# A change to a kernel

A Trainium2 kernel in raw Bass. Each change is traced through the code before it is run; then its result is given, and at the end why.

## The inputs

From the reference program:

~~~python
D_MODEL = 1024
BATCH = 1
SEQ = 256
DEPTH = 2
HEAD_DIM = 64
FOX_HEADS = 4
SB_HEADS = 4
MLA_HEADS = 4
MLA_Q_RANK = 256
MLA_KV_RANK = 128
MLA_NOPE_DIM = 64
MLA_ROPE_DIM = 32
MLA_V_DIM = 128
ROPE_THETA = 10000.0
BLOCK_Q = 128
FOX_W = FOX_HEADS * HEAD_DIM
SB_W = SB_HEADS * HEAD_DIM
MLA_W = MLA_HEADS * MLA_V_DIM
MIX_W = FOX_W + SB_W + MLA_W
IN_SPLITS = (FOX_W, FOX_W, FOX_W, FOX_HEADS, SB_W, SB_W, SB_W, MLA_Q_RANK, MLA_KV_RANK, MLA_ROPE_DIM)
IN_W = sum(IN_SPLITS)
PEER_HEADS = 8
PEER_NKEYS = 128
PEER_EXPERTS = PEER_NKEYS * PEER_NKEYS
PEER_QDIM = 128
PEER_TOPK = 16
TOKEN_CHUNK = 128
PLE_DIM = 256
EPS = 1e-6
kernel_name = "hymba_fox_stickbreak_mla_peer_trunk"
_drawn_inputs = setup_inputs
def setup_inputs(seed: int = 0) -> dict:
    key = jax.random.key(seed)
    ks = jax.random.split(key, 24)
    f32 = jnp.float32
    def normal(k, shape, scale):
        return jax.random.normal(k, shape, f32) * scale
    def gain(k, shape):
        return 1.0 + 0.02 * jax.random.normal(k, shape, f32)
    return {
        "x": normal(ks[0], (BATCH, SEQ, D_MODEL), 1.0),
        "p": normal(ks[1], (DEPTH, BATCH, SEQ, PLE_DIM), 1.0),
        "positions": jnp.broadcast_to(jnp.arange(SEQ, dtype=jnp.int32), (BATCH, SEQ)),
        "norm_mix_g": gain(ks[2], (DEPTH, D_MODEL)),
        "w_in": normal(ks[3], (DEPTH, D_MODEL, IN_W), D_MODEL ** -0.5),
        "b_forget": jax.random.uniform(ks[4], (DEPTH, FOX_HEADS), f32, 1.0, 5.0),
        "mla_q_norm_g": gain(ks[5], (DEPTH, MLA_Q_RANK)),
        "w_uq": normal(ks[6], (DEPTH, MLA_Q_RANK, MLA_HEADS * (MLA_NOPE_DIM + MLA_ROPE_DIM)), MLA_Q_RANK ** -0.5),
        "mla_kv_norm_g": gain(ks[7], (DEPTH, MLA_KV_RANK)),
        "w_ukv": normal(ks[8], (DEPTH, MLA_KV_RANK, MLA_HEADS * (MLA_NOPE_DIM + MLA_V_DIM)), MLA_KV_RANK ** -0.5),
        "mix_out_norm_g": gain(ks[9], (DEPTH, MIX_W)),
        "w_o": normal(ks[10], (DEPTH, MIX_W, D_MODEL), MIX_W ** -0.5),
        "norm_ffn_g": gain(ks[11], (DEPTH, D_MODEL)),
        "peer_w_query": normal(ks[12], (DEPTH, D_MODEL, PEER_HEADS * PEER_QDIM), D_MODEL ** -0.5),
        "peer_sub_keys": normal(ks[13], (DEPTH, PEER_HEADS, 2, PEER_NKEYS, PEER_QDIM // 2), (PEER_QDIM // 2) ** -0.5),
        "peer_u": normal(ks[14], (DEPTH, PEER_EXPERTS, D_MODEL), D_MODEL ** -0.5),
        "peer_v": normal(ks[15], (DEPTH, PEER_EXPERTS, D_MODEL), PEER_HEADS ** -0.5),
        "w_ple": normal(ks[16], (DEPTH, PLE_DIM, D_MODEL), PLE_DIM ** -0.5),
        "ple_norm_g": gain(ks[17], (DEPTH, D_MODEL)),
        "w_ple_gate": normal(ks[18], (DEPTH, D_MODEL, D_MODEL), D_MODEL ** -0.5),
        "final_norm_g": gain(ks[19], (D_MODEL,)),
    }
def setup_inputs(seed=0):
    import zlib
    import numpy as np
    out = dict(_drawn_inputs(seed))
    spreads = {}
    factors = {'mla_q_norm_g': 2.987, 'ple_norm_g': 24.427, 'final_norm_g': 8.086}
    for name, (base, spread) in spreads.items():
        noise = np.random.default_rng([zlib.crc32(name.encode()), seed]).standard_normal(out[name].shape)
        drawn = base * np.exp(spread * noise) if base else spread * noise
        out[name] = __import__('jax').numpy.asarray(drawn.astype(out[name].dtype))
    for name, factor in factors.items():
        out[name] = (out[name] * factor).astype(out[name].dtype)
    return out
~~~

## The kernel

This version passes the check below. Parts that the changes do not touch are left out, as marked.

~~~python
from contextlib import ExitStack
import numpy as np
import concourse.bass as bass
from concourse import mybir
ALU = mybir.AluOpType
ACT = mybir.ActivationFunctionType
AX_X = mybir.AxisListType.X
F32 = mybir.dt.float32
I32 = mybir.dt.int32
U32 = mybir.dt.uint32
P = 128
D = 1024
KT = D // P
SEQ, TILES, DEPTH = 256, 2, 2
STEPS = DEPTH * TILES
HEADS, HD = 4, 64
NOPE, ROPE, VD = 64, 32, 128
QK = NOPE + ROPE
QR, KVR = 256, 128
FOX_SCALE, MLA_SCALE = HD ** -0.5, QK ** -0.5
IN_W = 3 * 256 + 4 + 3 * 256 + QR + KVR + ROPE
EPS = 1e-6
PH, NKEY, TOPK = 8, 128, 16
EXPERTS = NKEY * NKEY
PAIRS = PH * TOPK
RING, GROUP = 8, 4
GROUPS = PAIRS // GROUP
# ... lines 28 to 30 left out
C_ID, C_LE, C_GT, C_ONE, C_CAUSAL, C_STRICT, C_SEL, C_FREQ, C_IOTA = 0, 128, 256, 384, 512, 640, 768, 1280, 1296
C_W = 1312
G_MIX, G_Q, G_KV, G_OUT, G_PLE, G_W = 0, 8, 10, 11, 19, 27
IN_LOADS = [("in", k) for k in range(KT)]
REST_LOADS = [("latent", 0)] + [("out", k) for k in range(KT // 2)] + \
             [("query", k) for k in range(KT // 2)] + [("keys", 0)]
EMBED_LOADS = [("ple", 0)] + [("gate", k) for k in range(KT // 2)]
CHUNKS, CHUNK_HEADS = 4, PH // 4
CHUNK_PAIRS = CHUNK_HEADS * TOPK
def layer_tile(s):
    return s // TILES, s % TILES
def weight_order():
    order = [(kind, k, 0) for kind, k in REST_LOADS]
    for w in range(STEPS):
        if w >= 1:
            order += [(kind, k, w - 1) for kind, k in EMBED_LOADS]
        if w + 1 < STEPS:
            order += [(kind, k, w + 1) for kind, k in (IN_LOADS if w >= 1 else []) + REST_LOADS]
    return order + [(kind, k, STEPS - 1) for kind, k in EMBED_LOADS]
class Shares:
    def __init__(self, stream, step, turns):
        self.stream, self.step, self.turns, self.n = stream, step, turns, 0
    def __call__(self):
        a = self.n * GROUPS // self.turns
# ... lines 55 to 64 stand in the diff
        n += (FRONT_TURNS + LEAVE_TURNS if w >= 1 else 0) + REST_TURNS + CHOOSE_TURNS
    return n
def share_out(stream, step, a, b):
    if a % 2 and a < b:
        stream.group(step, a // 2, 1)
        a += 1
    if b - a >= 4:
        stream.loop(step, a // 2, b // 2)
        a = b // 2 * 2
    while a < b:
        stream.group(step, a // 2, a % 2)
        a += 1
class Stream:
    def __init__(self, eng, body):
        self.eng, self.body = eng, body
    def group(self, step, i, half):
        self.body(step, i, half)
    def loop(self, step, lo, hi):
# ... lines 83 to 88 stand in the diff
    def nothing():
        pass
    ahead = parts["ahead"]
    parts["front"](0, ahead)
    parts["leave"](0, ahead)
    parts["rest"](0, ahead)
    parts["choose"](0, 0, ahead)
    parts["leave"](1, nothing)
    for w in range(STEPS):
        parts["begin"](w)
        turn = Shares(stream, w, window_turns(w))
        if w == 0:
# ... lines 101 to 106 stand in the diff
                parts["front"](w + 1, turn)
                parts["leave"](w + 1, turn)
            parts["rest"](w + 1, turn)
            for c in range(CHUNKS):
# ... lines 111 to 116 stand in the diff
    parts["embed"](STEPS - 1, nothing)
    parts["finish"](1)
def trunk(nc, x, p_t, pos, gains, forget_b, ffn_g, final_g, w_in, w_latent, w_out, w_query, keys,
          rows, w_ple, w_gate, consts, out):
    with ExitStack() as ctx:
        def sb(name, shape, dt=F32):
            return ctx.enter_context(nc.sbuf_tensor(name, shape, dt))
        def sem(name):
            return ctx.enter_context(nc.semaphore(name))
        ring = sb("ring", [P, RING, 2 * D])
# ... lines 127 to 129 left out
        hT = sb("hT", [P, KT, P])
# ... lines 131 to 136 left out
        fb = sb("fb", [P, DEPTH, HEADS])
# ... lines 138 to 140 left out
        posi = sb("posi", [P, TILES], I32)
# ... lines 142 to 157 left out
        F8 = sb("F8", [P, HEADS])
        FT = sb("FT", [P, SEQ])
# ... lines 160 to 176 left out
        part_i = sb("part_i", [P, 2, PH, TOPK], U32)
        part_f = sb("part_f", [P, 2, PH, TOPK])
        part_id = sb("part_id", [P, 2, PH, TOPK])
# ... lines 180 to 185 stand in the diff
        diag = sb("diag", [P, RING, P])
        acc = ctx.enter_context(nc.psum_tensor("acc", [P, 2, 512], F32))
        bank = [ctx.enter_context(nc.psum_tensor(f"bank{i}", [P, 512], F32)) for i in range(6)]
        ident = cst[:, C_ID:C_ID + P]
# ... lines 190 to 202 left out
        hT_next = xc[:, 1, :].rearrange("p (k c) -> p k c", k=KT)
        queryT = y[:, :].rearrange("p (h c) -> p h c", h=PH)
        def score(hp):
            hd, half = divmod(hp, 2)
            return bank[4 * half + hd // 4][:, hd % 4 * P:hd % 4 * P + P]
        x_in = [sem(f"x_in{t}") for t in range(TILES)]
        consts_in = sem("consts_in")
        small_in = sem("small_in")
# ... lines 211 to 213 left out
        row_in = [sem(f"row_in{i}") for i in range(RING)]
        dotted = sem("dotted")
        gelued = sem("gelued")
        weighted = sem("weighted")
        diag_ready = sem("diag_ready")
# ... lines 219 to 221 left out
        gate_ready = sem("gate_ready")
        dve_done = sem("dve_done")
        act_done = sem("act_done")
# ... lines 225 to 232 left out
        cum_copied = sem("cum_copied")
        slab_in = [sem(f"slab_in{k}") for k in range(KT)]
# ... lines 235 to 242 left out
        cum_ready = sem("cum_ready")
# ... lines 244 to 266 left out
        sig_ready = sem("sig_ready")
        result_ready = sem("result_ready")
        stored = sem("stored")
        def leave_banks(s):
            return (bank[2], bank[3]) if s == 1 else (bank[0], bank[1])
        order = weight_order()
        block = ctx.enter_context(nc.Block())
        def wait_products(eng, kind, s, last=KT):
            eng.wait_ge(weight_used, 1 + max(n for n, (a, k, b) in enumerate(order) if (a, b) == (kind, s) and k <= last))
        def front_banks(s):
            return [acc[:, 0, :], acc[:, 1, :], acc[:, 0, :], acc[:, 1, :]] if s == 1 else [b[:, :] for b in bank[2:6]]
        def waiter(eng):
            seen = {}
            def next_of(s, n=1):
                seen[s.name] = seen.get(s.name, 0) + n
                eng.wait_ge(s, seen[s.name])
            return next_of
        @block.sync
        def _(sp):
            def load(dst, src, s):
                sp.dma_start(dst, src).then_inc(s, 16)
# ... lines 288 to 299 stand in the diff
                "out": lambda l, k: w_out[l, 2 * k * P:2 * (k + 1) * P, :].rearrange("(a p) n -> p a n", p=P),
                "query": lambda l, k: w_query[l, 2 * k * P:2 * (k + 1) * P, :].rearrange("(a p) n -> p a n", p=P),
                "gate": lambda l, k: w_gate[l, 2 * k * P:2 * (k + 1) * P, :].rearrange("(a p) n -> p a n", p=P),
# ... lines 303 to 305 left out
            for n, (kind, k, s) in enumerate(order):
                if n >= WRING:
                    sp.wait_ge(weight_used, n - WRING + 1)
                src = source[kind](layer_tile(s)[0], k)
# ... lines 310 to 314 left out
                if n == WRING - 1:
                    load(gffn[:], ffn_g.partition_broadcast(P), late_in)
                    load(gfin[:], final_g.partition_broadcast(P), late_in)
                    load(pT[:], p_t.rearrange("(a p) s -> p a s", p=P), late_in)
# ... lines 319 to 323 left out
        def _(pool):
            for n in range(STEPS * PAIRS):
                w, k = divmod(n, PAIRS)
                if k % CHUNK_PAIRS == 0:
                    pool.wait_ge(ids_ready, n // CHUNK_PAIRS + 1)
                if n < RING:
                    pool.wait_ge(slab_used, n + 1)
                else:
                    pool.wait_ge(row_used, n - RING + 1)
                pool.indirect_dma_start(
                    out=ring[:, n % RING, :], out_offset=None, in_=rows,
                    in_offset=bass.IndirectOffsetOnAxis(ap=ids[:, w % 2, k:k + 1], axis=0),
                ).then_inc(row_in[n % RING], 16)
        @block.tensor
        def _(pe):
# ... lines 339 to 341 left out
                n = used[0] + ahead_by
                pe.wait_ge(weight_in[n % WRING], 16 * (n // WRING + 1))
                return wring[:, n % WRING, :]
# ... lines 345 to 351 stand in the diff
                        last = pe.matmul(acc[:, c, :], diag[:, j, :], ring[:, j, D + c * 512:D + c * 512 + 512],
                                         start=False, stop=True, skip_group_check=True)
                    last.then_inc(row_used, 1)
            def begin(w):
                if w == STEPS:
# ... lines 357 to 361 left out
                for c in range(2):
                    pe.matmul(acc[:, c, :], ident, h[:, w % 2, c * 512:c * 512 + 512],
                              start=True, stop=True, skip_group_check=True)
            def turn_rows(src):
                for k in range(KT):
                    last = pe.transpose(bank[k // 4][:, k % 4 * P:k % 4 * P + P], src[:, k * P:(k + 1) * P], ident)
                last.then_inc(turned, 1)
            def project(s, part, k, w, hT_s):
                b = front_banks(s)
                a, z = k == 0, k == KT - 1
# ... lines 372 to 382 left out
            def head_scores(s, qT, kT, width, fox):
                l, t = layer_tile(s)
                for kt in range(t + 1):
                    for hd in range(HEADS):
                        o = bank[kt][:, hd * P:(hd + 1) * P]
                        keys_at = slice(kt * P, (kt + 1) * P)
                        if fox:
                            pe.matmul(o, qT[:, hd, :], kT[:, hd // 2, keys_at], start=True, stop=False)
                            last = pe.matmul(o, cst[:, C_SEL + hd * P:C_SEL + (hd + 1) * P], FT[:, keys_at],
# ... lines 392 to 395 left out
            def turn_probs(s, src):
                l, t = layer_tile(s)
                next_of(probs_ready, HEADS)
                for kt in range(t + 1):
                    for hd in range(HEADS):
                        last = pe.transpose(bank[2 + kt][:, hd * P:(hd + 1) * P], src[:, hd, kt * P:(kt + 1) * P], ident)
                last.then_inc(probs_turned, 1)
            def weigh(s, dst, src, v, width):
                l, t = layer_tile(s)
# ... lines 405 to 409 left out
            def front(s, turn):
# ... lines 411 to 416 left out
                for k in range(KT):
# ... lines 418 to 422 left out
                    project(s, 0, k, w, hT)
                    last = project(s, 1, k, w, hT)
                    if s >= 1:
# ... lines 426 to 450 stand in the diff
            def leave(s, turn):
                l, t = layer_tile(s)
                cum, turned_lat = leave_banks(s)
                next_of(normed)
# ... lines 455 to 461 stand in the diff
                    pe.matmul(cum[:, 0:HEADS], ones, logf[:, 0, :], start=False, stop=True)
                last = pe.matmul(cum[0:HEADS, P:2 * P], logf[:, t, :], tri_le, start=True, stop=(t == 0))
# ... lines 464 to 469 stand in the diff
                next_of(cum_copied)
                if s != 1:
                    next_of(heads_ready, 8)
# ... lines 473 to 483 left out
                for b, src in ((4, qf), (5, kf)):
                    for hd in range(HEADS):
                        last = pe.transpose(bank[b][0:QK, hd * P:(hd + 1) * P], src[:, hd, :], ident)
# ... lines 487 to 518 left out
                for k in range(KT // 2):
                    w = weights()
                    b0, first, stop = ((2, True, True), (4, True, True), (0, True, False), (0, False, True))[k]
                    for a in range(2):
                        for c in range(2):
                            last = pe.matmul(bank[b0 + c][:, :], hT[:, 2 * k + a, :],
# ... lines 525 to 533 stand in the diff
                next_of(hT_ready, 2)
                for k in range(KT // 2):
                    w = weights()
                    for a in range(2):
                        for hd in range(PH):
                            last = pe.matmul(bank[2 + hd // 4][:, hd % 4 * P:hd % 4 * P + P],
                                             w[:, a * D + hd * P:a * D + (hd + 1) * P], hT[:, 2 * k + a, :],
# ... lines 541 to 549 stand in the diff
                    b = hp % 2 * 64
                    last = pe.matmul(score(hp), queryT[b:b + 64, hp // 2, :], w[b:b + 64, hp // 2 * P:(hp // 2 + 1) * P],
                                     start=True, stop=True)
                release(last)
# ... lines 554 to 560 stand in the diff
                w = weights()
                for c in range(2):
                    for k in range(2):
# ... lines 564 to 569 stand in the diff
                next_of(hT_ready, 2)
                for c in range(2):
                    for k in range(KT // 2):
                        w = weights(k if c == 0 else 0)
                        for a in range(2):
                            last = pe.matmul(bank[2 + c][:, :], hT[:, 2 * k + a, :],
                                             w[:, a * D + c * 512:a * D + c * 512 + 512],
                                             start=(k == 0 and a == 0), stop=(k == KT // 2 - 1 and a == 1))
                        if c == 1:
# ... lines 579 to 608 stand in the diff
                for hd in range(HEADS):
                    act.activation(src[:, hd, 0:(t + 1) * P], src[:, hd, 0:(t + 1) * P], ACT.Exp,
                                   bias=peak[:, slot, hd:hd + 1], scale=scale,
                                   accum_out=den[:, slot, hd:hd + 1]).then_inc(probs_ready, 1)
            def copy_probsT(s):
                l, t = layer_tile(s)
                next_of(probs_turned)
                for kt in range(t + 1):
                    act.activation(probsT[:, kt, :], bank[2 + kt][:, :], ACT.Copy).then_inc(probsT_ready, 1)
            def copy_heads(s):
                l, t = layer_tile(s)
                here = slice(t * P, (t + 1) * P)
                for b, qT, kT in zip(front_banks(s), (qTf, qTs), (kTf, kTs)):
                    q2 = b[:, 0:256].rearrange("p (g c) -> p g c", g=2)
                    pairs = qT[:].rearrange("p (g two) c -> p g two c", two=2)
                    for half in range(2):
                        r = slice(half * HD, (half + 1) * HD)
                        act.activation(pairs[r, :, half, :], q2[r, :, :], ACT.Copy).then_inc(heads_ready, 1)
                    act.activation(kT[:, :, here], b[:, 256:512].rearrange("p (g c) -> p g c", g=2),
                                   ACT.Copy).then_inc(heads_ready, 1)
            ahead_turn = [0]
            def ahead():
                n = ahead_turn[0]
                ahead_turn[0] += 1
                if n == 1:
# ... lines 634 to 640 stand in the diff
                for _ in range(FRONT_TURNS):
                    turn()
            def leave(s, turn):
                l, t = layer_tile(s)
                if s == 0:
                    act.wait_ge(zeroed, 3)
                    act.wait_ge(projected, 1)
                elif s == 1:
# ... lines 649 to 660 stand in the diff
                turn()
            def rest(s, turn):
                l, t = layer_tile(s)
                here = slice(t * P, (t + 1) * P)
# ... lines 665 to 668 left out
                for c in range(2):
                    kv = bank[3 + c][:, 0:384].rearrange("p (h c) -> p h c", h=2)
                    act.activation(kf[:, 2 * c:2 * c + 2, 0:NOPE], kv[:, :, 0:NOPE], ACT.Copy, scale=r).then_inc(latent_copied, 1)
                    act.activation(vm[:, t, 2 * c:2 * c + 2, :], kv[:, :, NOPE:NOPE + VD], ACT.Copy,
                                   scale=r).then_inc(latent_copied, 1)
                turn()
                exps(s, fox_s, 0, FOX_SCALE)
                next_of(full_turned)
                act.activation(qTm[0:QK, :, :], bank[4][0:QK, :].rearrange("p (h c) -> p h c", h=HEADS),
                               ACT.Copy).then_inc(full_ready, 1)
                act.activation(kTm[0:QK, :, here], bank[5][0:QK, :].rearrange("p (h c) -> p h c", h=HEADS),
                               ACT.Copy).then_inc(full_ready, 1)
# ... lines 681 to 683 left out
                for kt in range(t + 1):
                    act.activation(soft[:, kt, :], bank[kt][:, :], ACT.Abs, scale=FOX_SCALE).then_inc(act_done, 1)
                next_of(act_done, t + 1)
                for kt in range(t + 1):
                    act.activation(soft[:, kt, :], soft[:, kt, :], ACT.Exp, scale=-1.0).then_inc(act_done, 1)
                next_of(act_done, t + 1)
# ... lines 690 to 693 left out
                for kt in range(t + 1):
                    act.activation(soft[:, kt, :], logb[:, kt, :], ACT.Exp).then_inc(stick_exp, 1)
                turn()
# ... lines 697 to 709 stand in the diff
                                   ACT.Copy).then_inc(query_ready, 1)
            def choose(s, c, turn):
                turn()
                next_of(gate_in)
                part = best_v[:, c * CHUNK_HEADS:(c + 1) * CHUNK_HEADS, :]
# ... lines 715 to 723 stand in the diff
                        next_of(gate_half)
                    else:
# ... lines 726 to 732 stand in the diff
            next_of = waiter(dve)
# ... lines 734 to 740 stand in the diff
                    dve.tensor_tensor_reduce(out=u, in0=u, in1=xc[:, step % 2, :], scale=1.0, scalar=0.0,
                                             op0=ALU.mult, op1=ALU.add, accum_out=pre[:, j:j + 1]).then_inc(dotted, 1)
            def rsqrt(sizes, done=dve_done):
                n = len(sizes)
                v, g, a, b = (inv[:, i, 0:n] for i in range(4))
                for i, size in enumerate(sizes):
                    link(dve.tensor_scalar(inv[:, 0, i:i + 1], ssq[:, i:i + 1], 1.0 / size, EPS, ALU.mult, ALU.add))
                link(dve.tensor_scalar(g.bitcast(U32), v.bitcast(U32), 1, None, ALU.logical_shift_right))
                link(dve.tensor_scalar(g.bitcast(I32), g.bitcast(I32), -1.0, float(0x5f3759df), ALU.mult, ALU.add))
                for i in range(3):
                    link(dve.tensor_tensor(a, g, v, ALU.mult))
                    link(dve.scalar_tensor_tensor(out=b, in0=a, scalar=-0.5, in1=g, op0=ALU.mult, op1=ALU.mult))
                    last = dve.scalar_tensor_tensor(out=g, in0=b, scalar=1.5, in1=g, op0=ALU.add, op1=ALU.mult)
# ... lines 754 to 756 left out
            def squares(src, i, junk):
                link(dve.tensor_tensor_reduce(out=junk, in0=src, in1=src, scale=1.0, scalar=0.0,
                                              op0=ALU.mult, op1=ALU.add, accum_out=ssq[:, i:i + 1]))
            def norm_rows(src):
                squares(src, 0, rows_n[:, :])
                rsqrt([D])
                dve.tensor_scalar(rows_n[:, :], src, inv[:, 1, 0:1], None, ALU.mult).then_inc(normed, 1)
            def copy_hT(gain, hT=hT):
                next_of(turned)
                for c in range(2):
# ... lines 767 to 769 left out
                    else:
                        g = gain[:, 4 * c:4 * c + 4].unsqueeze(2).broadcast_to([P, 4, P])
                        ins = dve.tensor_tensor(hT[:, 4 * c:4 * c + 4, :], src, g, ALU.mult)
                    ins.then_inc(hT_ready, 1)
            def peaks(s, dst, slot, scale, fox):
                l, t = layer_tile(s)
                next_of(scored)
                for kt in range(t + 1):
# ... lines 778 to 780 left out
                    if fox:
                        link(dve.tensor_tensor(o, src, F8[:, :].unsqueeze(2).broadcast_to([P, HEADS, P]), ALU.add))
# ... lines 783 to 789 left out
                dve.tensor_scalar(peak[:, slot, :], peak[:, slot, :], -scale, None, ALU.mult).then_inc(peak_ready, 1)
            def normalised(dst, src, slot, width):
                next_of(probs_ready, HEADS)
                link(dve.reciprocal(den[:, slot, :], den[:, slot, :]))
                link(dve.tensor_tensor(dst, src.rearrange("p (h c) -> p h c", h=HEADS),
                                       den[:, slot, :].unsqueeze(2).broadcast_to([P, HEADS, width]), ALU.mult))
            def angles():
                link(dve.tensor_copy(posf[:], posi[:]))
                for t in range(TILES):
                    link(dve.tensor_scalar(ang[:, t, :], cst[:, C_FREQ:C_FREQ + HALF], posf[:, t:t + 1], None, ALU.mult))
                magic = 1.5 * 2.0 ** 23
                link(dve.tensor_scalar(turns_n[:], ang[:], float(1 / (2 * np.pi)), magic, ALU.mult, ALU.add))
                link(dve.tensor_scalar(turns_n[:], turns_n[:], magic, None, ALU.subtract))
                rest = 2 * np.pi
                for bits in (6, 14, 22, None):
                    part = float(np.float32(rest)) if bits is None else float(np.floor(rest * 2.0 ** (bits - 0)) / 2.0 ** (bits - 0))
                    rest -= part
                    link(dve.scalar_tensor_tensor(out=ang[:].rearrange("p t c -> p (t c)"),
                                                  in0=turns_n[:].rearrange("p t c -> p (t c)"), scalar=-part,
                                                  in1=ang[:].rearrange("p t c -> p (t c)"), op0=ALU.mult, op1=ALU.add))
# ... lines 810 to 812 left out
                dve.scalar_tensor_tensor(out=n2, in0=a2, scalar=-1.0, in1=a2, op0=ALU.mult,
                                         op1=ALU.max).then_inc(angles_ready, 1)
                dve.wait_ge(angles_ready, 1)
                dve.tensor_scalar(n2, n2, -1.0, float(np.pi / 2), ALU.mult, ALU.add).then_inc(angles_ready, 1)
            def front(s, turn):
                l, t = layer_tile(s)
                if s == 0:
                    for a in (qTf, qTs, FT):
# ... lines 821 to 827 left out
                copy_hT(gn[:, l, G_MIX:G_MIX + KT])
                for _ in range(FRONT_TURNS - 1):
                    turn()
            ahead_turn = [0]
            def ahead():
                n = ahead_turn[0]
                ahead_turn[0] += 1
                if n == 1:
                    dve.wait_ge(small_in, 32)
# ... lines 837 to 843 stand in the diff
                if s == 0:
                    dve.wait_ge(projected, 1)
                elif s == 1:
                    dve.wait_ge(slab_used, KT)
# ... lines 848 to 851 left out
                link(dve.tensor_tensor(z, b4[:, 256:260], fb[:, l, :], ALU.add))
                dve.scalar_tensor_tensor(out=zf[:, 1, :], in0=z, scalar=-1.0, in1=z, op0=ALU.mult,
# ... lines 854 to 859 left out
                dve.scalar_tensor_tensor(out=logf[:, t, :], in0=z, scalar=0.0, in1=zf[:, 2, :], op0=ALU.min,
                                         op1=ALU.subtract).then_inc(logf_ready, 1)
                next_of(latent_turned)
# ... lines 863 to 868 stand in the diff
                turn()
# ... lines 870 to 879 stand in the diff
                r = inv[:, 1, 0:1]
                link(dve.tensor_scalar(rot[:, 0:HEADS, :], q3[:, :, NOPE:QK], r, None, ALU.mult))
                link(dve.tensor_scalar(qf[:, :, 0:NOPE], q3[:, :, 0:NOPE], r, None, ALU.mult))
# ... lines 883 to 886 left out
                for i, (a, b) in enumerate(((x1, c_), (x2, s_), (x1, s_), (x2, c_))):
                    ins = dve.tensor_tensor(rot_p[:, i], a, b, ALU.mult)
# ... lines 889 to 895 left out
                peaks(s, fox_s, 0, FOX_SCALE, True)
                turn()
                next_of(soft_ready, t + 1)
                for kt in range(t + 1):
                    b = bank[kt][:, :]
                    link(dve.tensor_scalar(logb[:, kt, :], b, FOX_SCALE, 0.0, ALU.mult, ALU.min))
                    link(dve.tensor_tensor(logb[:, kt, :], logb[:, kt, :], soft[:, kt, :], ALU.subtract))
                    link(dve.scalar_tensor_tensor(out=lom[:, kt, :], in0=b, scalar=-FOX_SCALE, in1=logb[:, kt, :],
                                                  op0=ALU.mult, op1=ALU.add))
                strict4 = strict.unsqueeze(1).broadcast_to([P, HEADS, P])
                lom3 = lom[:, t, :].rearrange("p (h q) -> p h q", h=HEADS)
                dve.tensor_tensor(lom3, lom3, strict4, ALU.mult).then_inc(lom_ready, 1)
# ... lines 908 to 916 left out
                dve.tensor_tensor(soft3, soft3, strict4, ALU.mult).then_inc(stick_ready, 1)
# ... lines 918 to 926 left out
                dve.tensor_tensor(y[:, 512:1024].rearrange("p (h c) -> p h c", h=HEADS),
                                  bank[5][:, :].rearrange("p (h c) -> p h c", h=HEADS),
                                  den[:, 1, :].unsqueeze(2).broadcast_to([P, HEADS, VD]), ALU.mult).then_inc(normed, 1)
                turn()
                copy_hT(gn[:, l, G_OUT:G_OUT + KT])
                bounds = ((0, 256), (256, 512), (512, 1024))
# ... lines 933 to 940 stand in the diff
                        part = h[:, t, c * 512:(c + 1) * 512]
                        link(dve.scalar_tensor_tensor(out=part, in0=bank[b0 + c][:, :], scalar=inv[:, 1, i:i + 1],
                                                      in1=part, op0=ALU.mult, op1=ALU.add))
# ... lines 944 to 946 left out
                dve.tensor_tensor(xs, h[:, t, :], gffn[:, l, :], ALU.mult).then_inc(normed, 1)
                turn()
                copy_hT(None)
                squares(h[:, t, :], 0, rows_n[:, :])
# ... lines 951 to 958 stand in the diff
                link(ins)
                for i in lists:
                    dve.max_index(out=indices[:, i, 0:8], in_max=values[:, i, 0:8], in_values=data(i))
# ... lines 962 to 971 left out
            def choose(s, c, turn):
                l, t = layer_tile(s)
# ... lines 974 to 998 left out
                for half in range(2):
                    ins = dve.tensor_tensor(w4[half], part_f[:, half, hs].unsqueeze(3).broadcast_to(full), iota4,
                                            ALU.is_equal)
                link(ins)
                for half in range(2):
                    ins = dve.tensor_tensor(w4[half], w4[half], names[:, :, half, :].unsqueeze(2).broadcast_to(full),
                                            ALU.mult)
                link(ins)
                for half in range(2):
                    ins = dve.tensor_reduce(part_id[:, half, hs], w4[half], AX_X, ALU.add)
                link(ins)
                a, b = (part_id[:, i, hs].rearrange("p h k -> p (h k)") for i in range(2))
                link(dve.scalar_tensor_tensor(out=a, in0=a, scalar=float(NKEY), in1=b, op0=ALU.mult, op1=ALU.add))
                cols = slice(h0 * TOPK, (h0 + n) * TOPK)
                dve.tensor_scalar(ids[:, s % 2, cols], a, float(l * EXPERTS), None, ALU.add).then_inc(ids_ready, 1)
# ... lines 1014 to 1016 left out
                dve.tensor_tensor(gate[:, s % 2, cols].rearrange("p (h k) -> p h k", h=n), best_v[:, hs],
                                  gsum[:, 1, hs].unsqueeze(2).broadcast_to([P, n, TOPK]),
                                  ALU.mult).then_inc(gate_ready, 1)
                turn()
            def begin(w):
                if w == 0:
                    return
                dve.wait_ge(row_used, w * PAIRS)
                for c in range(2):
                    dve.tensor_copy(h[:, (w - 1) % 2, c * 512:(c + 1) * 512], acc[:, c, :]).then_inc(acc_read, 1)
                dve.wait_ge(acc_read, 2 * w)
            def embed(s, turn):
                l, t = layer_tile(s)
                turn()
# ... lines 1031 to 1038 stand in the diff
                    part = h[:, t, c * 512:(c + 1) * 512]
                    link(dve.tensor_tensor(g, g, bank[4 + c][:, :], ALU.mult))
                    link(dve.tensor_tensor(part, part, g, ALU.add))
            def finish(t):
                dst = (y, rows_n)[t]
                squares(h[:, t, :], 0, dst[:, :])
# ... lines 1045 to 1051 stand in the diff
    i = np.arange(P)
    c[:, C_ID:C_ID + P] = np.eye(P)
    c[:, C_LE:C_LE + P] = i[:, None] <= i[None, :]
# ... lines 1055 to 1058 left out
    for hd in range(HEADS):
        c[hd, C_SEL + hd * P:C_SEL + (hd + 1) * P] = -1.0 / FOX_SCALE
# ... lines 1061 to 1063 left out
def kernel(x, p, positions, norm_mix_g, w_in, b_forget, mla_q_norm_g, w_uq, mla_kv_norm_g, w_ukv,
# ... lines 1065 to 1074 left out
    arrays = {
        "x": np.asarray(x).reshape(SEQ, D),
        "p_t": np.asarray(p).reshape(DEPTH, SEQ, 256).transpose(0, 2, 1).reshape(DEPTH * 256, SEQ),
        "pos": np.asarray(positions).reshape(TILES, P).T,
        "gains": gains.transpose(2, 0, 1),
        "forget_b": np.asarray(b_forget),
# ... lines 1081 to 1102 left out
~~~

## The check

Each version is built for the chip and then run in the instruction-level simulator with its race detector on. The run must end, and the outputs must be finite and agree with the reference within bounds. A version can fail by a data race, a semaphore race, a deadlock, NaN or inf, wrong values, a read of memory that it has not written, or a refusal by the build. The simulator fills memory that was never written with NaN and refuses most reads of bytes that still belong to an earlier tile.

## Change 1, to the kernel above

~~~diff
--- before.py
+++ after.py
@@ -55,10 +55,14 @@
         self.n += 1
         b = self.n * GROUPS // self.turns
         assert self.n <= self.turns
-        self.stream(self.step, a, b)
-FRONT_TURNS, LEAVE_TURNS, REST_TURNS, CHOOSE_TURNS, EMBED_TURNS = 5, 1, 13, 2 * CHUNKS, 3
+        if self.n == self.turns and self.step == STEPS - 1:
+            self.stream(self.step, a, b - 1)
+            self.stream.last(self.step, b - 1)
+        else:
+            self.stream(self.step, a, b)
+FRONT_TURNS, LEAVE_TURNS, REST_TURNS, CHOOSE_TURNS, EMBED_TURNS = KT + 1, 1, 17, 2 * CHUNKS, 5
 def window_turns(w):
-    n = 1 + (EMBED_TURNS if w >= 1 else 0)
+    n = (1 if w + 1 < STEPS else 2) + (EMBED_TURNS if w >= 1 else 0)
     if w == 0:
         n += CHOOSE_TURNS - 2
     if w + 1 < STEPS:
@@ -83,6 +87,8 @@
         with self.eng.Fori(lo, hi) as i:
             for half in range(2):
                 self.body(step, i, half)
+    def last(self, step, g):
+        self.body(step, g // 2, g % 2, 1)
     def __call__(self, step, a, b):
         share_out(self, step, a, b)
 def walk(stream, parts):
@@ -101,6 +107,7 @@
             for c in range(1, CHUNKS):
                 parts["choose"](0, c, turn)
         if w >= 1:
+            parts["lift"](w - 1)
             parts["embed"](w - 1, turn)
         if w + 1 < STEPS:
             if w >= 1:
@@ -111,6 +118,8 @@
                 parts["choose"](w + 1, c, turn)
         else:
             parts["finish"](0)
+            turn()
+            parts["lift"](w)
         assert turn.n == turn.turns - 1
         turn()
     parts["begin"](STEPS)
@@ -180,6 +189,7 @@
         gsum = sb("gsum", [P, 2, PH])
         gate = sb("gate", [P, 2, PAIRS])
         ids = sb("ids", [P, 2, PAIRS], I32)
+        table_spare = sb("table_spare", [P, 1])
         pre = sb("pre", [P, RING])
         gel = sb("gel", [P, RING])
         act_w = sb("act_w", [P, RING])
@@ -288,12 +298,12 @@
             load(h[:, 0, :], x[0:P, :], x_in[0])
             load(cst[:], consts, consts_in)
             load(gn[:], gains, consts_in)
+            load(fb[:], forget_b.partition_broadcast(P), small_in)
+            load(posi[:], pos, small_in)
             for k in range(KT):
                 load(ring[:, k, 0:IN_W], w_in[0, k * P:(k + 1) * P, :], slab_in[k])
-                if k == 3:
+                if k == 1:
                     load(h[:, 1, :], x[P:2 * P, :], x_in[1])
-            load(fb[:], forget_b.partition_broadcast(P), small_in)
-            load(posi[:], pos, small_in)
             source = {
                 "in": lambda l, k: w_in[l, k * P:(k + 1) * P, :],
                 "latent": lambda l, k: w_latent[l],
@@ -345,7 +355,7 @@
             def release(last):
                 used[0] += 1
                 last.then_inc(weight_used, 1)
-            def experts(step, i, half):
+            def experts(step, i, half, unit=GROUP):
                 for j in range(half * GROUP, half * GROUP + GROUP):
                     pe.wait_ge(diag_ready, step * PAIRS + i * RING + j + 1)
                     for c in range(2):
@@ -426,25 +436,23 @@
                         release(last)
                     elif k == KT - 1:
                         last.then_inc(projected, 1)
-                    if k % 2 and k < KT - 1:
-                        turn()
-                turn()
+                    turn()
             ahead_turn = [0]
             def ahead():
                 n = ahead_turn[0]
                 ahead_turn[0] += 1
-                if n == 2:
+                if n == 3:
                     next_of(normed)
                     turn_rows(rows_n)
-                first = {5: (0, 2), 6: (2, 3), 7: (3, 5), 8: (5, 6), 9: (6, 7), 10: (7, 8)}.get(n, (0, 0))
-                second = {12: (0, 2), 13: (2, 3), 16: (3, 5), 18: (5, 6), 19: (6, 8)}.get(n, (0, 0))
-                if n == 5:
+                first = {9: (0, 2), 10: (2, 3), 11: (3, 5), 12: (5, 6), 13: (6, 7), 14: (7, 8)}.get(n, (0, 0))
+                second = {27: (0, 8)}.get(n, (0, 0))
+                if n == 9:
                     next_of(hT_ready, 2)
                 for k in range(*first):
                     last = project(1, 0, k, ring[:, k, :], hT_next)
                     if k == KT - 1:
                         last.then_inc(ahead_heads, 1)
-                if n == 12:
+                if n == 27:
                     next_of(heads_ready, 6)
                 for k in range(*second):
                     project(1, 1, k, ring[:, k, :], hT_next).then_inc(slab_used, 1)
@@ -455,7 +463,8 @@
                 for k in range(3):
                     last = pe.transpose(turned_lat[:, k * P:(k + 1) * P], lat[:, k * P:(k + 1) * P], ident)
                 last.then_inc(latent_turned, 1)
-                turn()
+                if s == 0:
+                    turn()
                 next_of(logf_ready)
                 pe.matmul(cum[:, 0:HEADS], tri_le, logf[:, t, :], start=True, stop=(t == 0))
                 if t:
@@ -464,6 +473,8 @@
                 if t:
                     last = pe.matmul(cum[0:HEADS, P:2 * P], logf[:, 0, :], ones, start=False, stop=True)
                 last.then_inc(cum_ready, 1)
+                if s > 0:
+                    turn()
             def rest(s, turn):
                 l, t = layer_tile(s)
                 next_of(latT_ready)
@@ -525,9 +536,7 @@
                                              w[:, a * D + c * 512:a * D + c * 512 + 512],
                                              start=(first and a == 0), stop=(stop and a == 1), skip_group_check=True)
                     release(last)
-                    if k == 1:
-                        turn()
-                turn()
+                    turn()
                 next_of(normed)
                 turn_rows(xc[:, s % 2, :])
                 turn()
@@ -541,9 +550,7 @@
                                              start=(k == 0 and a == 0 and hd % 4 == 0),
                                              stop=(k == KT // 2 - 1 and a == 1), skip_group_check=True)
                     release(last)
-                    if k == 1:
-                        turn()
-                turn()
+                    turn()
                 next_of(query_ready, 2)
                 w = weights()
                 for hp in range(2 * PH):
@@ -554,7 +561,7 @@
             def choose(s, c, turn):
                 turn()
                 turn()
-            def embed(s, turn):
+            def lift(s):
                 l, t = layer_tile(s)
                 if s == 0:
                     pe.wait_ge(late_in, 48)
@@ -564,6 +571,8 @@
                         last = pe.matmul(bank[4 + c][:, :], pT[:, 2 * l + k, t * P:(t + 1) * P],
                                          w[:, k * D + c * 512:k * D + c * 512 + 512], start=(k == 0), stop=(k == 1))
                 release(last)
+            def embed(s, turn):
+                l, t = layer_tile(s)
                 pe.wait_ge(acc_read, 2 * (s + 1))
                 turn_rows(h[:, t, :])
                 turn()
@@ -579,30 +588,31 @@
                             release(last)
                         elif k == KT // 2 - 1:
                             last.then_inc(gate_half, 1)
-                    turn()
-            walk(Stream(pe, experts), {"front": front, "leave": leave, "rest": rest, "choose": choose, "embed": embed,
+                        if k % 2:
+                            turn()
+            walk(Stream(pe, experts), {"front": front, "leave": leave, "rest": rest, "choose": choose, "embed": embed, "lift": lift,
                                        "begin": begin, "finish": lambda t: None, "ahead": ahead})
         @block.scalar
         def _(act):
             next_of = waiter(act)
-            def experts(step, i, half):
-                j0 = half * GROUP
-                cols = bass.ds(i * RING + j0, GROUP)
-                act.wait_ge(dotted, step * PAIRS + i * RING + j0 + GROUP)
-                act.activation(gel[:, j0:j0 + GROUP], pre[:, j0:j0 + GROUP], ACT.Gelu).then_inc(gelued, 1)
-                act.wait_ge(gelued, step * GROUPS + 2 * i + half + 1)
-                for j in range(j0, j0 + GROUP):
-                    last = act.activation(act_w[:, j:j + 1], gate[:, step % 2, bass.ds(i * RING + j, 1)], ACT.Copy,
-                                          scale=gel[:, j:j + 1])
-                last.then_inc(weighted, 1)
-                act.wait_ge(weighted, step * GROUPS + 2 * i + half + 1)
-                for j in range(j0, j0 + GROUP):
-                    act.activation(diag[:, j, :], ident, ACT.Copy, scale=act_w[:, j:j + 1]).then_inc(diag_ready, 1)
-            def stream(step, a, b):
-                if b > a:
-                    act.wait_ge(gate_ready, step * CHUNKS + -(-b * GROUP // CHUNK_PAIRS))
-                experts_stream(step, a, b)
-            experts_stream = Stream(act, experts)
+            def experts(step, i, half, unit=GROUP):
+                for n, j0 in enumerate(range(half * GROUP, (half + 1) * GROUP, unit)):
+                    group = step * GROUPS + 2 * i + half + n + 1
+                    act.wait_ge(dotted, step * PAIRS + i * RING + j0 + unit)
+                    act.activation(gel[:, j0:j0 + unit], pre[:, j0:j0 + unit], ACT.Gelu).then_inc(gelued, 1)
+                    act.wait_ge(gelued, group)
+                    for j in range(j0, j0 + unit):
+                        last = act.activation(act_w[:, j:j + 1], gate[:, step % 2, bass.ds(i * RING + j, 1)], ACT.Copy,
+                                              scale=gel[:, j:j + 1])
+                    last.then_inc(weighted, 1)
+                    act.wait_ge(weighted, group)
+                    for j in range(j0, j0 + unit):
+                        act.activation(diag[:, j, :], ident, ACT.Copy, scale=act_w[:, j:j + 1]).then_inc(diag_ready, 1)
+            class GatedStream(Stream):
+                def __call__(self, step, a, b):
+                    if b > a:
+                        act.wait_ge(gate_ready, step * CHUNKS + -(-b * GROUP // CHUNK_PAIRS))
+                    share_out(self, step, a, b)
             def exps(s, src, slot, scale):
                 l, t = layer_tile(s)
                 next_of(peak_ready)
@@ -634,7 +644,7 @@
                     act.wait_ge(angles_ready, 2)
                     act.activation(sin[:], ang[:], ACT.Sin).then_inc(trig_ready, 1)
                     act.activation(cos[:], turns_n[:], ACT.Sin).then_inc(trig_ready, 1)
-                if n == 11:
+                if n == 16:
                     next_of(ahead_heads)
                     copy_heads(1)
             def front(s, turn):
@@ -649,12 +659,12 @@
                     act.wait_ge(slab_used, KT)
                 else:
                     wait_products(act, "in", s)
-                if s != 1:
-                    copy_heads(s)
                 next_of(forget_in)
                 act.activation(zf[:, 2, :], zf[:, 1, :], ACT.Exp, scale=-1.0).then_inc(act_done, 1)
                 next_of(act_done)
                 act.activation(zf[:, 2, :], zf[:, 2, :], ACT.Ln, bias=1.0).then_inc(forget_ln, 1)
+                if s != 1:
+                    copy_heads(s)
                 next_of(latents_left)
                 for dst, b in zip((vf, vs), front_banks(s)[2:]):
                     act.activation(dst[:, t, :], b[:, 0:256], ACT.Copy).then_inc(heads_ready, 1)
@@ -697,13 +707,8 @@
                 exps(s, mla_s, 1, MLA_SCALE)
                 turn()
                 copy_probsT(s)
-                turn()
-                turn()
-                turn()
-                turn()
-                turn()
-                turn()
-                turn()
+                for _ in range(REST_TURNS - 6):
+                    turn()
                 wait_products(act, "query", s)
                 for c in range(2):
                     act.activation(queryT[:, 4 * c:4 * c + 4, :], bank[2 + c][:, :].rearrange("p (h c) -> p h c", h=4),
@@ -715,9 +720,10 @@
                 act.activation(part, part, ACT.Exp, scale=ffn_r[:, s % 2:s % 2 + 1]).then_inc(gate_exp, 1)
                 turn()
             def embed(s, turn):
-                turn()
-                turn()
-                turn()
+                for _ in range(EMBED_TURNS):
+                    turn()
+                act.activation(table_spare[:], ident[:, 0:1], ACT.Sigmoid).then_inc(act_done, 1)
+                next_of(act_done)
                 next_of(ple_r)
                 for c in range(2):
                     if c == 0:
@@ -726,7 +732,7 @@
                         wait_products(act, "gate", s)
                     act.activation(gate_s[:, c * 512:(c + 1) * 512], bank[2 + c][:, :], ACT.Sigmoid,
                                    scale=inv[:, 1, 0:1]).then_inc(sig_ready, 1)
-            walk(stream, {"front": front, "leave": leave, "rest": rest, "choose": choose, "embed": embed,
+            walk(GatedStream(act, experts), {"front": front, "leave": leave, "rest": rest, "choose": choose, "embed": embed, "lift": lambda s: None,
                           "begin": lambda w: None, "finish": lambda t: None, "ahead": ahead})
         @block.vector
         def _(dve):
@@ -734,7 +740,7 @@
             def link(ins):
                 ins.then_inc(dve_done, 1)
                 next_of(dve_done)
-            def experts(step, i, half):
+            def experts(step, i, half, unit=GROUP):
                 for j in range(half * GROUP, half * GROUP + GROUP):
                     dve.wait_ge(row_in[j], (step * (PAIRS // RING) + i + 1) * 16)
                     u = ring[:, j, 0:D]
@@ -837,7 +843,7 @@
                     angles()
                     dve.wait_ge(x_in[1], 16)
                     norm_rows(h[:, 1, :])
-                if n == 3:
+                if n == 4:
                     copy_hT(gn[:, 0, G_MIX:G_MIX + KT], hT_next)
             def leave(s, turn):
                 l, t = layer_tile(s)
@@ -863,6 +869,10 @@
                 dve.tensor_tensor(latT[:], leave_banks(s)[1][:, 0:384].rearrange("p (k c) -> p k c", k=3),
                                   gn[:, l, G_Q:G_Q + 3].unsqueeze(2).broadcast_to([P, 3, P]),
                                   ALU.mult).then_inc(latT_ready, 1)
+                next_of(cum_ready)
+                cum = leave_banks(s)[0]
+                link(dve.tensor_scalar(F8[:], cum[:, 0:HEADS], 1.0 / FOX_SCALE, None, ALU.mult))
+                dve.tensor_copy(FT[0:HEADS, t * P:(t + 1) * P], cum[0:HEADS, P:2 * P]).then_inc(cum_copied, 1)
                 squares(lat[:, 0:QR], 0, rows_n[:, 0:QR])
                 squares(lat[:, QR:], 1, rows_n[:, QR:QR + KVR])
                 rsqrt([QR, KVR], latent_r)
@@ -870,10 +880,6 @@
             def rest(s, turn):
                 l, t = layer_tile(s)
                 here = slice(t * P, (t + 1) * P)
-                next_of(cum_ready)
-                cum = leave_banks(s)[0]
-                link(dve.tensor_scalar(F8[:], cum[:, 0:HEADS], 1.0 / FOX_SCALE, None, ALU.mult))
-                dve.tensor_copy(FT[0:HEADS, here], cum[0:HEADS, P:2 * P]).then_inc(cum_copied, 1)
                 turn()
                 wait_products(dve, "latent", s)
                 q3 = bank[2][:, 0:384].rearrange("p (h c) -> p h c", h=HEADS)
@@ -933,8 +939,8 @@
                 for i, (a, b) in enumerate(bounds):
                     squares(y[:, a:b], i, rows_n[:, a:b])
                 rsqrt([b - a for a, b in bounds])
-                turn()
-                turn()
+                for _ in range(KT // 2):
+                    turn()
                 for i, (b0, slab) in enumerate(((2, 0), (4, 1), (0, 3))):
                     wait_products(dve, "out", s, slab)
                     for c in range(2):
@@ -951,8 +957,8 @@
                 rsqrt([D])
                 link(dve.tensor_copy(ffn_r[:, s % 2:s % 2 + 1], inv[:, 1, 0:1]))
                 link(dve.tensor_scalar(xs, xs, inv[:, 1, 0:1], None, ALU.mult))
-                turn()
-                turn()
+                for _ in range(KT // 2):
+                    turn()
             def top16(lists, values, indices, data, spare):
                 for i in lists:
                     ins = dve.max(out=values[:, i, 0:8], in_=data(i))
@@ -1031,8 +1037,8 @@
                 copy_hT(gn[:, l, G_PLE:G_PLE + KT])
                 squares(h[:, t, :], 0, rows_n[:, :])
                 rsqrt([D], ple_r)
-                turn()
-                turn()
+                for _ in range(EMBED_TURNS - 1):
+                    turn()
                 for c in range(2):
                     next_of(sig_ready)
                     g = gate_s[:, c * 512:(c + 1) * 512]
@@ -1045,7 +1051,7 @@
                 rsqrt([D])
                 dve.scalar_tensor_tensor(out=dst[:, :], in0=h[:, t, :], scalar=inv[:, 1, 0:1], in1=gfin[:],
                                          op0=ALU.mult, op1=ALU.mult).then_inc(result_ready, 1)
-            walk(Stream(dve, experts), {"front": front, "leave": leave, "rest": rest, "choose": choose, "embed": embed,
+            walk(Stream(dve, experts), {"front": front, "leave": leave, "rest": rest, "choose": choose, "embed": embed, "lift": lambda s: None,
                                         "begin": begin, "finish": finish, "ahead": ahead})
 def constants():
     c = np.zeros((P, C_W), np.float32)
~~~

### Trace

1. The hunks in order.
 - `Shares`: in step 3 the last share splits off its last group into `stream.last`. FRONT/REST/EMBED turns go 5/13/3 to 9/17/5. `window_turns` gives 2 base turns in step 3.
 - `walk`: new `lift` part (ple product into `bank[4]`, `bank[5]`), and an extra `turn()` then `lift(3)` after `finish(0)`.
 - New SBUF `table_spare` [P,1].
 - Sync: `fb`, `posi` load earlier; `h[:,1]` after slab 1.
 - PE: turns finer in front, rest, embed; `ahead` indices change; in `leave` the turn moves past `cum_ready` when s > 0.
 - ACT: `experts` takes `unit`; `GatedStream`; `copy_heads` after the Ln; copy at n 16; a dummy Sigmoid.
 - DVE: `cum` copy moves from `rest` to `leave`; `copy_hT` at n 4; turn counts.

2. Do the turn counts still agree on all engines? Front: PE had k=1,3,5 and one after, plus one in unprinted lines, making 5; now 8+1=9. ACT loops `FRONT_TURNS`; DVE loops 8 plus the same unprinted one. Rest: PE gains 2 in "out" and 2 in "query", 13+4=17. ACT had 7 in the replaced run and 6 elsewhere; now 11+6=17. DVE gains 2+2. Embed: PE 1 + 2 per c = 5; ACT 5; DVE 1+4. All equal.

3. Does `assert turn.n == turn.turns - 1` hold?
 - Window 0: 1+6+17+8=32; used 6+17+8=31.
 - Windows 1 and 2: 1+5+9+1+17+8=41; used 40.
 - Window 3: 2+5=7; used 5 and the extra one, 6.
 Each holds.

4. Last share, step 3: n=7, a=6*32//7=27, b=32. `stream(3,27,31)`, then `last(3,31)` gives i=15, half=1, unit=1. On ACT `j0` is 4,5,6,7 and the dotted waits are 384+120+j0+1 = 509..512, one increment per row. `group` is 96+30+1+n+1 = 128..131. After 127 groups `gelued` stands at 127, so each single increment meets its wait; `weighted` likewise. `diag_ready` still rises once per row, and PE waits 509..512. For unit=4 the inner loop runs once with n=0, giving the old values.

5. Does `last` skip the gate wait? The preceding call with b=31 waits `step*CHUNKS + ceil(124/32)` = 12+4, all chunks of step 3, so columns 124..127 are covered. `GatedStream` inherits `group`, `loop` and `last`, so the names resolve.

6. Could `pre`, `gel`, `act_w` or `diag` be overwritten under the finer units? Each unit touches its own column, and `act_w` readers wait on `weighted`. Slot j is refilled only through `row_used`, which follows PE's reading of `diag`. No row follows 511.

7. `lift(3)` writes banks 4 and 5 while DVE `embed(2)` multiplies `g` by `bank[4 + c]`. Is PE held back? PE's own stream has no direct wait on that read. The extra turn is the sixth: a=5*32//7=22, b=27. PE there waits on `diag_ready` for group 22 of step 3. ACT makes that only after `dotted` for those rows, and DVE issues those reductions in its own sixth turn, after `embed(2)` and `finish(0)`. The bank 4 and 5 reads are `link`ed, so they have completed before that turn. The write is ordered after the read.

8. Weight order for `lift`: EMBED_LOADS put ("ple",0) before the gates. `lift(2)`, gates of 2, `lift(3)`, gates of 3 match `order`, so `wait_products(..."gate"...)` counts hold. `late_in` is awaited in `lift(0)`. After `begin(4)`, `embed(3)` uses banks 0,1 for turning and 2,3 for gates, leaving 4,5 alone; DVE reads them after `sig_ready`, which follows the gate products on in-order PE.

9. Moved `cum` copy. DVE in `leave` now waits `cum_ready` before its turn. With s > 0 a PE turn first would need DVE's turn: a cycle? PE's turn now follows `last.then_inc(cum_ready, 1)`, so PE needs only `normed` and `logf_ready`, both raised earlier by DVE. For s=0 PE's turn stays first, but it is `ahead` n=9, whose wait is `hT_ready` = 4, met by DVE's n=4 in front. No cycle.

10. `FT` and `F8` now are written earlier. Readers of the old `FT` are PE's fox scores in the previous `rest`; `cum_ready` is raised by a later matmul, and the Trainium skill's TensorE page states that matmuls complete in program order. `F8` is read by DVE alone, in `rest`. DVE reads `cum` after `cum_ready`; for s=1 that is `bank[2]`, later the latent target, but PE's `rest` runs `next_of(latT_ready)` then `next_of(cum_copied)` before the unprinted matmuls. Bank conflict closed.

11. ACT's `leave`: Exp and Ln now precede `copy_heads`. `forget_in` comes from DVE reading `b4`, which does not wait on heads in the printed lines; DVE lines 848 to 851 are left out. ACT's reads of `front_banks[0:2]` are separate banks from DVE's latent banks, and banks 4 and 5 are still read after `latents_left`. Total `heads_ready` is still 8 in step 0.

12. `ahead` runs 9+1+17+2=29 turns, n 0..28. DVE n=1 writes `rows_n`; PE n=3 waits `normed`, turns it into banks 0,1; DVE n=4 reads. These sit in front, after its own `copy_hT`. First half: n 9..14 covers k 0..7, ending at rest turn index 4, as before (old n=10). ACT's copy at n=16 is rest index 6, formerly 5, so `qTf` and `qTs` are overwritten no earlier than before, and only after `ahead_heads`, which follows step 0's head scores if they precede that turn.

13. Second half at n=27, the first choose turn: PE waits `heads_ready` 8+6=14, and ACT raised the last six at n=16. All eight k increment `slab_used`; the old schedule ended at the same place. `acc` is restarted only after the copy. `hT_next` is `xc[:,1,:]`, next written by step 1's `rest`. Pool waits `slab_used` n+1 before filling slot n, so slabs stay intact longer.

14. Loads: `small_in` is two DMAs with wait 32; `x_in[1]` has its own semaphore. Order on the queue is not relied on.

15. Gate turns in PE `embed`: experts use no weight slots, so `weights(k)` peeks stay valid, and `gate_half` still precedes ACT's sigmoid. `table_spare` is written from `ident` and waited through `act_done`, balanced by `next_of`; nothing reads it. It adds a few bytes.

16. Forecast: nothing found that fails. The riskiest new access is `lift(3)` writing banks 4 and 5, closed by the added sixth turn through `pe.wait_ge(diag_ready, ...)`. The next is the early `cum_ready` wait, closed by moving PE's turn after it. The residue is in unprinted lines, unchanged by the diff.

Verdict before the run: it passes the check (chance of passing: 86 in 100).

### Result

The version passed the check.

## Why change 1 passed

A near version failed with a data race:

~~~text
PsumBankConflict: PSUM bank conflict (core 0): DVE READ(bank4) and the earlier PE WRITE(bank4) both use PSUM bank 6, partitions 0-31, and nothing orders them: the earlier instruction is PE instruction #2186 and engine DVE is only synchronized with PE instructions through #2168.
Prior Instruction I-5132 :  PE Matmult out=[dt.float32@bank4_set:[[512, 128], [1, 512]]] in=[dt.float32@wring_set+7168:[[8192, 128], [1, 512]], dt.float32@pT_set+896:[[1024, 128], [1, 128]]] start_tensor_calc=False stop_tensor_calc=True tile_size=(128, 128) tile_position=(0, 0) 
[cut]
~~~

From that version to this one:

~~~diff
--- before.py
+++ after.py
@@ -63,5 +63,5 @@
 FRONT_TURNS, LEAVE_TURNS, REST_TURNS, CHOOSE_TURNS, EMBED_TURNS = KT + 1, 1, 17, 2 * CHUNKS, 5
 def window_turns(w):
-    n = 1 + (EMBED_TURNS if w >= 1 else 0)
+    n = (1 if w + 1 < STEPS else 2) + (EMBED_TURNS if w >= 1 else 0)
     if w == 0:
         n += CHOOSE_TURNS - 2
@@ -119,4 +119,5 @@
         else:
             parts["finish"](0)
+            turn()
             parts["lift"](w)
         assert turn.n == turn.turns - 1
~~~

The place that could most easily break is `parts["lift"](w)` in the last window. It writes `bank[4]` and `bank[5]`, which DVE reads in embed(2) through `dve.tensor_tensor(g, g, bank[4 + c][:, :], ALU.mult)`.

The added `turn()` before it keeps this right. It is share six of seven, groups 22 to 26 of step 3. PE waits there on `diag_ready`; ACT raises that only after `dotted`, and DVE raises `dotted` for those rows after embed(2) and `finish(0)`. The bank reads are `link`ed, so they are complete by then. PE's later products are therefore ordered behind them.

The near version lacked that `turn()` and its count in `window_turns`, so PE went from its fifth embed turn straight to lift(3). Its message names a PE write of `bank4`, instruction #2186, with DVE synchronised only through #2168. The operand `pT_set+896` is (2·1+1)·256+128: layer 1, k=1, tile 1, hence lift(3). The DVE instruction is not named in the printed part, but the code leaves only the embed(2) multiply: DVE's earlier bank reads precede the `hT_ready` that PE awaits in embed(2), and its embed(3) read follows `sig_ready`, raised after gate products that PE issues after lift(3).

In the kernel before the change this product sat inside `embed`, so for step 3 it ran after the window's last turn and `begin`.

The deciding rule is the Trainium skill's PSUM page and the message: two engines must not use one bank and quadrant unordered.

On a chip. No chip run of this version is shown, and a pass in the simulator leaves that open.

The trace in hindsight. The forecast was right. Step 7 decided it: it asked whether PE is held back from banks 4 and 5 and followed `diag_ready`, `dotted` and the linked reads through the sixth turn, with a=22 and b=27. Steps 3 and 4 recount correctly: 32, 41 and 7 turns, waits 509 to 512, groups 128 to 131. 

Steps 11 and 12 rested partly on left-out lines, for the `forget_in` path and the place of step 0's head scores ("if they precede that turn"). The result settles both doubts in the simulator.

To carry over. When a PSUM write is moved earlier than the turns that used to separate it from another engine's read of the same bank, find the wait chain that still orders the two. Here a matching turn on every engine, counted in `window_turns`, supplies it.
